# A change to a kernel

A Trainium2 kernel in raw Bass. Each change is traced through the code before it is run; then its result is given, and at the end why.

## The inputs

From the reference program:

~~~python
D_MODEL = 1024
BATCH = 1
SEQ = 1024
DEPTH = 1
MIX_DIM = D_MODEL
RWKV_HEADS = 8
RWKV_HEAD_DIM = 64
RWKV_DIM = RWKV_HEADS * RWKV_HEAD_DIM
LORA_W = 64
LORA_A = 64
LORA_G = 128
DIFF_HEADS = 4
DIFF_HEAD_DIM = 64
DIFF_DIM = DIFF_HEADS * 2 * DIFF_HEAD_DIM
RWKV_COLS = 3 * RWKV_DIM + LORA_W + LORA_A + LORA_G
DIFF_COLS = 3 * DIFF_DIM
IN_COLS = RWKV_COLS + DIFF_COLS
Q_BLOCK = 128
D_FF = 2816
CONV_WIDTH = 3
DECAY_SCALE = math.exp(-0.5)
RWKV_LN_EPS = 64e-5
NORM_EPS = 1e-6
SUBLN_EPS = 1e-5
NEG_INF = -1e30
CHUNK = 64
HEAD_DIM = 64
H_FOX = 8
H_CHK = 8
W_FOX = H_FOX * HEAD_DIM
W_CHK = H_CHK * HEAD_DIM
LEFT_CHUNKS = 8
MAX_REL = 128
N_REL = 2 * MAX_REL + 1
N_BRANCH = 2
D_FF_2 = 4 * D_MODEL
EPS = 1e-6
NEG = -1e30
N_IN = 3 * W_FOX + H_FOX + 3 * W_CHK + N_BRANCH * D_MODEL
SPLITS = tuple(np.cumsum([W_FOX, W_FOX, W_FOX, H_FOX, W_CHK, W_CHK, W_CHK]).tolist())
_drawn_inputs = setup_inputs
def setup_inputs(seed=0):
    out = dict(first_inputs(seed))
    for name, value in second_inputs(seed + 1).items():
        if name != "x":
            out[name + "_2"] = value
    return out
def setup_inputs(seed=0):
    import zlib
    import numpy as np
    out = dict(_drawn_inputs(seed))
    spreads = {}
    factors = {'k_k': 8.0,
     'ln_x_b': 5.452,
     'lambda_q1': 8.0,
     'conv_b': 3.24,
     'norm1_2': 8.0,
     'rel_bias_2': 3.632,
     'norm2_2': 4.076,
     'final_norm_2': 2.673}
    for name, (base, spread) in spreads.items():
        noise = np.random.default_rng([zlib.crc32(name.encode()), seed]).standard_normal(out[name].shape)
        drawn = base * np.exp(spread * noise) if base else spread * noise
        out[name] = __import__('jax').numpy.asarray(drawn.astype(out[name].dtype))
    for name, factor in factors.items():
        out[name] = (out[name] * factor).astype(out[name].dtype)
    return out
~~~

## The kernel

This version passes the check below. Parts that the changes do not touch are left out, as marked.

~~~python
import math
from contextlib import ExitStack
import numpy as np
import concourse.bass as bass
from concourse import mybir
F32 = mybir.dt.float32
F32R = mybir.dt.float32r
ALU = mybir.AluOpType
ACT = mybir.ActivationFunctionType
AX_X = mybir.AxisListType.X
P = 128
T = 1024
# ... lines 13 to 16 left out
RWKV_TILES = 4
RWKV_HEAD = 64
LORA = 64
DIFF_HEADS = 4
# ... lines 21 to 65 left out
class Steps:
    def __init__(self, sem, names):
        self.sem, self.names, self.at = sem, names, 0
        self.index = {name: k for k, name in enumerate(names)}
        assert len(self.index) == len(names)
    def start(self, eng):
        eng.sem_inc(self.sem, len(self.names))
    def done(self, instruction, name):
        assert self.names[self.at % len(self.names)] == name, (name, self.names[self.at % len(self.names)])
        self.at += 1
        instruction.then_inc(self.sem, 1)
    def wait(self, eng, name, j):
        eng.wait_ge(self.sem, j * len(self.names) + (len(self.names) + self.index[name] + 1))
    def wait_last(self, eng, names, j):
        if names:
            self.wait(eng, max(names, key=self.index.get), j)
    def wait_iterations(self, eng, j):
        eng.wait_ge(self.sem, j * len(self.names) + len(self.names))
def build_program(nc, a, out):
    ctx = ExitStack()
    with ctx:
# ... lines 87 to 90 left out
        def sem(name):
            return ctx.enter_context(nc.semaphore(name))
        def dram(name, shape):
            return nc.dram_tensor(name, shape, F32, kind="Internal").ap()
        xh = at("xh", 0, [P, KT, T], F32R)
        xl = at("xl", 32, [P, KT, T], F32R)
# ... lines 97 to 178 left out
        kk = at("kk", 176, [P, T])
        kb = at("kb", 180, [P, T])
# ... lines 181 to 199 left out
        pc = at("pc", 200.75, [P, 2 * TT])
        rk_heads = at("rk_heads", 205.125, [P, RWKV_TILES, 2])
        pc_diag = at("pc_diag", 44, [P, 2 * TT, CHUNK])
        y_mix = at("y_mix", 140, [P, T])
# ... lines 204 to 280 left out
        def split_hi(act, n, s, first=False):
            act.wait_ge(w_loaded[s], 8 * (n - s) + 16)
            if not first:
                act.wait_ge(mm_done, n - 1)
            nc.scalar.activation(wh[:, s, :, :], wraw[:, s, :, :], ACT.Copy).then_inc(w_hi, 1)
        def split_lo(pool, n, s, first=False):
            pool.wait_ge(w_hi, n + 1)
            nc.gpsimd.tensor_tensor(wl[:, s, :, :], wraw[:, s, :, :], wh[:, s, :, :].bitcast(F32),
                                    ALU.subtract).then_inc(w_lo, 1)
        def unit_products(pe, n, s, ready=None, first=False, x=None, before=None):
            hi, lo = x or (xh, xl)
# ... lines 292 to 294 left out
            for kt in range(KT):
# ... lines 296 to 299 left out
                mm = three_products(2 * s, wh[:, s, kt, :], wl[:, s, kt, :], hi[:, kt, :], lo[:, kt, :],
# ... lines 301 to 369 left out
        def prep_act(act, r, q, gain, ready):
            kt, tile = r % KT, src_first[r % 4] if r < KT else src[:, r % 2, :]
            act.wait_ge(ready[0], ready[1])
            nc.scalar.activation(xh[:, kt, :], tile, ACT.Identity, scale=col(gain, kt)).then_inc(x_hi, 1)
            square_act(act, q, tile)
        def prep_dve(dve, r, q, gain, sums=False):
            kt, tile = r % KT, src_first[r % 4] if r < KT else src[:, r % 2, :]
            dve.wait_ge(x_hi, r + 1)
            nc.vector.scalar_tensor_tensor(out=xl[:, kt, :], in0=tile, scalar=col(gain, kt),
                                           in1=xh[:, kt, :].bitcast(F32), op0=ALU.mult, op1=ALU.subtract)\
# ... lines 380 to 391 left out
        def paced_units(pe, n, s, r0, q0, k):
            def products(u, kt):
                t = (s + u) % 2
                return three_products(2 * t, wh[:, t, kt, :], wl[:, t, kt, :], xh[:, kt, :], xl[:, kt, :],
# ... lines 396 to 412 left out
        lora_ready = sem("lora_ready")
        gl_ready = sem("gl_ready")
        lora_w_ready = sem("lora_w_ready")
        rkv_ready = sem("rkv_ready")
        gate_w_ready = sem("gate_w_ready")
        masks = sem("masks")
        lora_act = sem("lora_act")
        rk_heads_ready = sem("rk_heads_ready")
        NBLK = TT
        SQUARINGS = 5
        UNIT = 6 * KT
        MASKS = 15
        ROWS = [slice(0, CHUNK), slice(CHUNK, P)]
        pre_pe = Steps(sem("pre_pe"), ["d0", "i0", "d1", "i1"])
        pre_norm = Steps(sem("pre_norm"), ["n0", "n1"])
# ... lines 428 to 435 stand in the diff
        sc_act = Steps(sem("sc_act"), ["tA0", "tA1"])
        sc_dve = Steps(sem("sc_dve"), ["SB00", "SB01", "SB10", "SB11", "SN0", "SN1"])
        rw_pe = Steps(sem("rw_pe"), ["M00", "N00", "M01", "N01", "tV0", "tV1", "N10", "N11", "bonus", "M10", "M11", "W10", "W11",
                                     "N20", "N21", "M20", "M21", "W20", "W21", "N30", "N31", "M30", "M31", "W30",
                                     "W31", "N40", "N41", "SK0", "W40", "W41", "SK1", "W50", "W51", "AV0", "AV1",
                                     "tB0", "tB1", "tK0", "tK1", "X00", "X10", "X01", "X11", "KV", "Phi0", "Phi1", "G",
                                     "Psi"] + [f"S{c}" for c in range(1, 9)] + ["YL"] +
                      [f"S{c}" for c in range(9, 15)] + ["YS"])
        rw_act = Steps(sem("rw_act"), ["m00", "n00", "m01", "n01", "tV0", "tV1", "n10", "n11", "bonus", "m10", "m11",
                                       "n20", "n21", "m20", "m21", "n30", "n31", "m30", "m31", "n40", "n41",
                                       "AV0", "AV1", "tB0", "tB1", "tK0", "tK1", "X00", "X10", "X01", "X11"] +
                       [f"S{c}" for c in range(15)])
        rw_dve = Steps(sem("rw_dve"), ["U10", "V11", "U11", "U20", "V21", "U21", "U30", "V31", "U31", "SK00", "SK01",
                                       "U40", "V41", "U41", "SK10", "SK11", "U50", "U51", "Phi0", "Phi1", "G0", "G1",
                                       "Y0", "Y1"])
        rw_pool = Steps(sem("rw_pool"), ["I0", "I1", "pcI", "bv"])
        out_pe = Steps(sem("out_pe"), ["tY0", "tY1", "gate0", "gate1"])
# ... lines 453 to 458 stand in the diff
        def rkv_of(j, k):
            return rkv[:, k, :] if j else rkv0[k][:, :]
        def lora_bank(j, k):
            return 3 + 4 * k if j else k
        def norm_bank(j, h):
            return 2 + 4 * h if j else 4 + h
        def prepare_pe(pe, j, what):
            mm = nc.tensor.matmul
            if what == "lora0" or what == "lora1":
                h = int(what[-1])
                half = slice(h * HALF, (h + 1) * HALF)
                if h == 0:
                    pe.wait_ge(lora_w_ready, 32 * j + 32)
                if h == 0 and j:
                    rw_act.wait(pe, "bonus", j - 1)
                elif h == 1:
# ... lines 475 to 478 left out
                elif h == 1:
                    pre_act.wait(pe, "a0", j)
                pre_pe.done(mm(ps[:, lora_bank(j, 1), :], lora_w[64:128, :], wa[64:128, half], start=True, stop=True), f"i{h}")
            else:
# ... lines 483 to 485 left out
                for h in range(2):
                    pre_norm.done(mm(ps[:, norm_bank(j, h), :], headones[:, :], kk[:, h * HALF:(h + 1) * HALF], start=True,
                                   stop=True), f"n{h}")
        def scores_of_block(pe, j, b):
            if b == 0:
                pre_dve.wait(pe, "Bt", j)
                if j:
                    rw_dve.wait(pe, "G1", j - 1)
            elif b == 4 and j == 0:
# ... lines 495 to 535 left out
        def level_pe(pe, j, l, what):
# ... lines 537 to 543 left out
            elif what == "W":
# ... lines 545 to 578 left out
        def out_bank(j):
            return 3 if j == RWKV_TILES - 1 else 1
        def turn_out_pe(pe, j):
            out_dve.wait(pe, "norm", j)
            for h in range(2):
                for i in range(4):
                    ins = nc.tensor.transpose(ps[:, out_bank(j) + 4 * h, i * P:(i + 1) * P], yb[:, 4 * h + i, :, :],
                                              ident[:, :])
                out_pe.done(ins, f"tY{h}")
        def gate_pe(pe, j):
            pe.wait_ge(gate_w_ready, 16 * j + 16)
            out_act.wait(pe, "ln1", j)
            for h in range(2):
                out_pe.done(nc.tensor.matmul(ps[:, out_bank(j) + 4 * h, :], gate_w[:, :],
                                             gl[:, h * HALF:(h + 1) * HALF], start=True, stop=True), f"gate{h}")
        def out_first(pe, tiles):
            n = U_OUT
# ... lines 596 to 603 stand in the diff
            if kt == 3:
                mm.then_inc(mm_done, 1)
        def x_products_pe(pe, j, hh, g):
            for i in range(4):
                b = 4 * g + i
                for r in range(2):
                    ins = tile64(ps[ROWS[r], 4 * hh + g, i * P:(i + 1) * P], mm_um[ROWS[r], hh, b, 0, :],
                                 mm_av[ROWS[r], b, hh, :, :], start=True, stop=True)
            rw_pe.done(ins, f"X{hh}{g}")
        def local_outputs_pe(pe, j, b):
            for part in range(2):
                for hh in range(2):
                    for r in range(2):
                        left, right = ((mm_sb[ROWS[r], hh, b, 1, :], mm_x[ROWS[r], hh, b, 1, :]) if part == 0 else
                                       (mm_sk[ROWS[r], hh, b, 1, :], v_t[ROWS[r], b, ROWS[hh]]))
# ... lines 619 to 622 left out
        def rwkv_pe(pe, j):
            last = j == RWKV_TILES - 1
# ... lines 625 to 631 left out
            for b in range(NBLK):
                ins = nc.tensor.matmul(ps[:, 3, 2 * b:2 * b + 2], (rkv[:, 0, :] if j else kk)[:, b * P:(b + 1) * P], rk_heads[:, j, :],
# ... lines 634 to 647 left out
            pre_dve.wait(pe, "Kt", j)
# ... lines 649 to 718 left out
            for c in range(1, 15):
# ... lines 720 to 727 left out
                elif not last:
# ... lines 729 to 747 left out
        def prepare_act(act, j, what):
            if what[:4] == "lora":
                h = int(what[-1])
                half = slice(h * HALF, (h + 1) * HALF)
                if h == 0:
                    pre_dve.wait(act, "A", j - 1)
# ... lines 754 to 757 left out
            elif what == "ksq":
                act.wait_ge(rkv_ready, 48 * j + 48)
                pre_dve.wait(act, "Bt", j - 1)
                pre_root.done(fn_act(kk[:, :], rkv_of(j, 1), ACT.Square, scale=col("k_k", j)), "ksq")
            elif what == "root":
                for h in range(2):
                    pre_norm.wait(act, f"n{h}", j)
                    pre_root.done(fn_act(kb[:, h * HALF:(h + 1) * HALF], ps[:, norm_bank(j, h), :], ACT.Sqrt), f"r{h}")
            else:
                pre_dve.wait(act, "pc", j - 1)
# ... lines 768 to 799 left out
        def square_out_act(act, j):
            out_dve.wait(act, "center", j)
            out_act.done(fn_act(y_sq[:, :, :, :], yb[:, :, :, :], ACT.Square), "square")
        def root_out_act(act, j):
            out_dve.wait(act, "var", j)
            out_act.done(fn_act(y_rs[:, :, :], y_rs[:, :, :], ACT.Sqrt, bias=small[:, 1:2], scale=1.0 / CHUNK), "root")
        def ln_act(act, j):
            for h in range(2):
                out_pe.wait(act, f"tY{h}", j)
                out_act.done(fn_act(y_mix[:, h * HALF:(h + 1) * HALF], ps[:, out_bank(j) + 4 * h, :], ACT.Identity,
                                    bias=col("ln_x_b", j), scale=col("ln_x_w", j)), f"ln{h}")
        def hi_act(act, j):
            out_dve.wait(act, "gate1", j)
            out_act.done(fn_act(xh[:, j, :], y_mix[:, :], ACT.Copy), "hi")
        def rwkv_act(act, j):
            last = j == RWKV_TILES - 1
# ... lines 816 to 870 left out
        def prepare_dve(dve, j, what):
            tt, stt = nc.vector.tensor_tensor, nc.vector.scalar_tensor_tensor
            done = pre_dve.done
            k = rkv_of(j, 1)
            if what == "sum":
                pre_act.wait(dve, "w1", j)
                pre_act.wait(dve, "Pi", j - 1)
                pre_sum.done(nc.vector.tensor_tensor_scan(css[:, :], chunk_mask[:, :], sg[:, :], 0.0, ALU.mult, ALU.add), "css")
                pre_sum.wait(dve, "css", j)
                pre_sum.done(tt(sg[:, :], css[:, :], sg[:, :], ALU.subtract), "cp")
            elif what == "clamp":
                pre_root.wait(dve, "r1", j)
                done(nc.vector.tensor_scalar(kb[:, :], kb[:, :], 1e-12, None, ALU.max), "clamp")
                pre_dve.wait(dve, "clamp", j)
            elif what[:2] == "rc":
                part = kb[:, int(what[2]) * (T // 4):(int(what[2]) + 1) * (T // 4)]
                done(nc.vector.reciprocal(part, part), what)
            elif what == "keys":
                pre_dve.wait(dve, "rc3", j)
                pre_norm.wait(dve, "n1", j)
                done(stt(out=kk[:, :], in0=k, scalar=col("k_k", j), in1=kb[:, :], op0=ALU.mult, op1=ALU.mult), "kk")
                pre_dve.wait(dve, "kk", j)
                pre_act.wait(dve, "a1", j)
                done(tt(kb[:, :], kk[:, :], iclr[:, :], ALU.mult), "kb")
            elif what == "mixed":
                pre_dve.wait(dve, "kb", j)
                done(nc.vector.tensor_scalar(iclr[:, :], iclr[:, :], 1.0, col("k_a", j), ALU.subtract, ALU.mult), "ka")
                pre_dve.wait(dve, "ka", j)
                done(stt(out=k, in0=iclr[:, :], scalar=1.0, in1=k, op0=ALU.add, op1=ALU.mult), "km")
            elif what == "decayed":
                pre_act.wait(dve, "Pp", j)
                rw_pe.wait(dve, "SK1", j - 1)
                rw_dve.wait(dve, "G1", j - 1)
                done(stt(out=ar[:, :, 0, :], in0=blocks(kk[:, :]), scalar=-1.0, in1=blocks(sg[:, :]), op0=ALU.mult,
# ... lines 905 to 910 stand in the diff
                done(tt(ktl[:, :], k, dec_inv[:, :], ALU.mult), "Kt")
                rw_pool.wait(dve, "pcI", j - 1)
                done(nc.vector.tensor_copy(pc[:, 0:T // CHUNK], dec[:, CHUNK - 1:T:CHUNK]), "pc")
        def scores_dve(dve, j):
            tt = nc.vector.tensor_tensor
            both = causal2[:, :, :].unsqueeze(1).broadcast_to([P, 4, 2, CHUNK])
            for g in range(2):
                sc_pe.wait(dve, f"SB{g}", j)
                for hh in range(2):
                    bank = ps[:, 4 * hh + 2 * g, :].rearrange("p (b k c) -> p b k c", b=4, k=2)
                    sc_dve.done(tt(mm_sb[:, hh, 4 * g:4 * g + 4, :, :], bank, both, ALU.mult), f"SB{g}{hh}")
        def strict_scores_dve(dve, j):
            sc_pe.wait(dve, "SN", j)
            for hh in range(2):
                bank = ps[:, 3 + 4 * hh, :].rearrange("p (b c) -> p b c", b=NBLK)
# ... lines 926 to 949 left out
        def gate_dve(dve, j):
            for h in range(2):
                out_pe.wait(dve, f"gate{h}", j)
                out_act.wait(dve, f"ln{h}", j)
                part = slice(h * HALF, (h + 1) * HALF)
                out_dve.done(nc.vector.tensor_tensor(y_mix[:, part], ps[:, out_bank(j) + 4 * h, :], y_mix[:, part], ALU.mult),
                             f"gate{h}")
        def center_dve(dve, j):
# ... lines 958 to 963 left out
            out_dve.done(tt(yb[:, :, :, :], yb[:, :, :, :],
                            y_mean[:, :, :].unsqueeze(3).broadcast_to([P, NBLK, 2, CHUNK]), ALU.subtract), "center")
# ... lines 966 to 968 left out
        def var_dve(dve, j):
            out_act.wait(dve, "square", j)
            out_dve.done(nc.vector.tensor_reduce(y_rs[:, :, :], y_sq[:, :, :, :], AX_X, ALU.add), "var")
        def scale_dve(dve, j):
            out_act.wait(dve, "root", j)
# ... lines 974 to 978 left out
        def rwkv_dve(dve, j):
            tt = nc.vector.tensor_tensor
            last = j == RWKV_TILES - 1
# ... lines 982 to 986 left out
            if j == 0:
                for s in range(2):
                    dve.wait_ge(stage_stored[s], STAGES1)
                prepare_dve(dve, 0, "ends")
# ... lines 991 to 993 left out
            if not last:
                prepare_dve(dve, j + 1, "sum")
# ... lines 996 to 999 left out
            if not last:
                prepare_dve(dve, j + 1, "clamp")
                prepare_dve(dve, j + 1, "rc0")
            level_dve(dve, j, 5)
            if not last:
                prepare_dve(dve, j + 1, "rc1")
                prepare_dve(dve, j + 1, "rc2")
            if j:
                gate_dve(dve, j - 1)
            if not last:
                prepare_dve(dve, j + 1, "rc3")
                prepare_dve(dve, j + 1, "keys")
            for r in range(2):
                rw_pe.wait(dve, f"Phi{r}", j)
                rw_pool.wait(dve, "pcI", j)
                rw_dve.done(tt(mm_phi[:, r:2 * NBLK:2, :], ps[:, 2 + 4 * r, :].rearrange("p (b c) -> p b c", b=NBLK),
                               pc_diag[:, r:2 * NBLK:2, :], ALU.add), f"Phi{r}")
            rw_pe.wait(dve, "G", j)
            for r in range(2):
# ... lines 1019 to 1026 stand in the diff
            rw_pool.wait(dve, "bv", j)
            for hh in range(2):
                rw_dve.done(tt(yb[:, :, hh, :], ps[:, 1 + 4 * hh, :].rearrange("p (b c) -> p b c", b=NBLK),
                               yb[:, :, hh, :], ALU.add), f"Y{hh}")
            if last:
# ... lines 1032 to 1037 stand in the diff
            rw_pe.wait(pool, "tK1", j - 1)
            pre_dve.wait(pool, "Bt", j)
            pre_pool.done(tt(chunks(bhc), chunks(bt), ends, ALU.mult), "Bh")
            pre_dve.wait(pool, "Kt", j)
            pre_pool.done(tt(chunks(khc), chunks(ktl), ends, ALU.mult), "Kh")
        def prepare_pool(pool, j):
            tt = nc.gpsimd.tensor_tensor
            if j:
# ... lines 1046 to 1052 stand in the diff
            out_pool.done(nc.gpsimd.tensor_tensor(xl[:, j, :], y_mix[:, :], xh[:, j, :].bitcast(F32), ALU.subtract),
                          "lo")
        def rwkv_pool(pool, j):
            tt = nc.gpsimd.tensor_tensor
            rw_pe.wait(pool, "YS", j - 1)
            for hh in range(2):
                sc_dve.wait(pool, f"SB1{hh}", j)
                rw_pool.done(tt(mm_um[:, hh, :, 0, :], mm_sb[:, hh, :, 0, :],
                                head_ident[:, :].unsqueeze(1).broadcast_to([P, NBLK, CHUNK]), ALU.add), f"I{hh}")
            if j == 0:
                for s in range(2):
                    pool.wait_ge(stage_stored[s], STAGES1)
                key_ends_pool(pool, 0)
            pre_dve.wait(pool, "pc", j)
            rw_dve.wait(pool, "Phi1", j - 1)
            rw_pool.done(tt(pc_diag[:, :, :], head_ident[:, :].unsqueeze(1).broadcast_to([P, 2 * NBLK, CHUNK]),
                            pc[:, :].unsqueeze(2).broadcast_to([P, 2 * NBLK, CHUNK]), ALU.mult), "pcI")
            rw_act.wait(pool, "bonus", j)
            out_pe.wait(pool, "tY1", j - 1)
            rw_pool.done(tt(yb[:, :, :, :], v_t[:, :, :].rearrange("p b (h c) -> p b h c", h=2),
                            bonus[:, :, :].unsqueeze(3).broadcast_to([P, NBLK, 2, CHUNK]), ALU.mult), "bv")
            if j:
# ... lines 1075 to 1082 stand in the diff
        lam_pe = sem("lam_pe")
        HEADS1, FIRST1 = DIFF_HEADS, 12
        ORDER1 = [*range(14, 26), 12, 13, 0, 4, 8, 1, 5, 9, 2, 6, 10, 3, 7, 11]
        THREE1 = [[12], [12], [12], [12], [12, 12], [12, 12], [12, 12], [12, 12]]
        LEAD1, TAIL1 = [12, 12], [24, 12, 12, 12, 12, 48]
        BEGIN1 = [6, 6, 6, 6]
        FILL1 = [[[0], [6], [6], [6], *THREE1[4:]], [[6], *THREE1[1:]], [[6], *THREE1[1:]],
                 [[6], *THREE1[1:6], [6, 6], [6, 6]]]
        def groups1(n):
            return range(n // 4 + 1)
        def unit_ends1():
            ends, made = {}, sum(LEAD1)
            for b in range(HEADS1):
                made += BEGIN1[b]
                for n in range(TT):
# ... lines 1098 to 1104 left out
        ENDS1 = unit_ends1()
# ... lines 1106 to 1159 left out
        d1_pe, d1_act, d1_dve = (Steps(sem(name), names)
# ... lines 1161 to 1174 left out
        def stage1_free(eng, u):
            if u == 0:
                eng.wait_ge(src_stored[1], 16 * 4)
            elif u >= 2 and u - 2 < 8:
                eng.wait_ge(hl1_lo, u - 1)
            elif u >= 2:
                eng.wait_ge(stage_stored[u % 2], 16 * ((u - 2 - 8) // 2 + 1))
        def d1_program_pe(pe):
# ... lines 1183 to 1185 left out
            def fill(count):
                for _ in range(count):
                    u, k = divmod(made[0], UNIT)
                    n = FIRST1 + u
# ... lines 1190 to 1195 left out
                    x = (xh, xl, xh)[part]
# ... lines 1197 to 1205 left out
            def scores(b, n):
# ... lines 1207 to 1210 left out
                elif b:
# ... lines 1212 to 1241 left out
            def output(b, n):
# ... lines 1243 to 1248 left out
                elif b:
# ... lines 1250 to 1257 left out
            pe.wait_ge(evac_done, FIRST1)
# ... lines 1259 to 1295 left out
        def d1_program_act(act):
# ... lines 1297 to 1335 left out
            for b in range(HEADS1):
# ... lines 1337 to 1340 left out
                for n in range(TT):
                    if n == 1 and b:
                        root(b - 1)
                    d1_pe.wait(act, f"t{b}{n}0", 0)
                    if n >= 2:
                        d1_pe.wait(act, f"o{b}{n - 2}", 0)
                    elif b:
                        d1_pe.wait(act, f"o{b - 1}{TT - 2 + n}", 0)
                    size = min(n + 1, 4) * P
                    d1_act.done(fn(pt1[:, n % 2, 0:size], ps[:, 4, 0:size], ACT.Copy), f"pt{b}{n}0")
                    if n in (2, 3) and b:
                        output(b - 1, n - 2)
                    if n == 5 and b:
                        store(b - 1)
                    if n + 1 < TT:
                        scale(b, n + 1)
                    if n + 2 < TT:
# ... lines 1358 to 1368 stand in the diff
            output(b, 0)
            output(b, 1)
            act.wait_ge(lora_ready, 16)
            nc.scalar.activation(wa[0:64, :], wa[0:64, :], ACT.Tanh).then_inc(lora_act, 1)
            store(b)
            prepare_act(act, 0, "ksq")
            split_hi(act, IN_TILES - 1, 1)
            prepare_act(act, 0, "root")
            prepare_act(act, 0, "lora0")
            prepare_act(act, 0, "lora1")
            act.wait_ge(gl_ready, 16)
            nc.scalar.activation(gl[:, :], gl[:, :], ACT.Sigmoid).then_inc(lora_act, 1)
            split_hi(act, IN_TILES, 0)
            prepare_act(act, 0, "decays")
        def d1_program_dve(dve):
# ... lines 1384 to 1424 left out
            def low(b, h):
                d1_act.wait(dve, f"ot{b}{h}", 0)
                d1_dve.done(stt(out=ost1_lo[:, h, :], in0=ps[:, 4, :], scalar=small[:, 4:5],
                                in1=ost1[:, h, :].bitcast(F32), op0=ALU.mult, op1=ALU.subtract), f"lo{b}{h}")
            def evac(u):
                dve.wait_ge(mm_done, FIRST1 + u + 1)
                if u == 13:
                    dve.wait_ge(parked1_stored, 32 * HEADS1)
                elif u == 12:
                    d1_pe.wait(dve, f"o{HEADS1 - 1}{TT - 1}", 0)
                elif u:
# ... lines 1436 to 1441 left out
            def shift(count=None):
                for u in shifts[:count]:
                    tile = ORDER1[FIRST1 + u]
                    dve.wait_ge(evac_done, FIRST1 + u + 1)
                    dve.wait_ge(shift_done, 1)
                    if u < 12:
                        nc.vector.tensor_tensor(diff_t[:, :], shifted[:, 0:T], shifted[:, 1:T + 1], ALU.subtract)\
                            .then_inc(shift_done, 1)
                    else:
# ... lines 1451 to 1454 left out
                        nc.vector.tensor_tensor(diff_t[:, 1:T], of[:, 0:T - 1], of[:, 1:T], ALU.subtract)\
# ... lines 1456 to 1466 left out
            for b in range(HEADS1):
# ... lines 1468 to 1472 left out
                for n in range(TT):
# ... lines 1474 to 1490 left out
                    shift()
                    for u in ENDS1.get((b, n), ()):
                        evac(u)
                    if n == TT - 1 and b + 1 < HEADS1:
                        slope(b + 1)
                        maxima(b + 1, 0)
            b = HEADS1 - 1
            output(b, TT - 1)
            shift()
            normed(b)
            low(b, 0)
            low(b, 1)
            evac(11)
            shift()
            for what in ("clamp", "rc0", "rc1", "rc2", "rc3", "sum"):
# ... lines 1506 to 1514 stand in the diff
        def d1_loads(sp, b):
            if b:
                d1_pe.wait(sp, f"s{b - 1}{TT - 1}", 0)
                d1_pe.wait(sp, f"tv{b - 1}1", 0)
            for to, of, m, to_half, of_half in ((qs1, qk1_hi, 0, 0, 0), (qs1, qk1_lo, 0, 1, 0), (qs1, qk1_lo, 1, 0, 1),
                                                (qs1, qk1_hi, 1, 1, 1), (kh1, qk1_hi, 0, 0, 0), (kh1, qk1_hi, 0, 1, 0),
                                                (kh1, qk1_hi, 1, 0, 1), (kh1, qk1_hi, 1, 1, 1)):
                tile = b if to is qs1 else 4 + b
                sp.dma_start(to[ROWS[to_half], m, :].bitcast(F32), of[tile][ROWS[of_half], :]).then_inc(d1_loaded, 16)
            sp.dma_start(kl1[:, :].bitcast(F32), qk1_lo[4 + b]).then_inc(d1_loaded, 16)
            sp.dma_start(vraw1[:, :], proj1[22 + b]).then_inc(d1_loaded, 16)
        def d1_program_sp(sp):
            for b in range(HEADS1 + 1):
                for n in range(TT if b < HEADS1 else 1):
                    if n == 5 and b + 1 < HEADS1:
                        d1_loads(sp, b + 1)
                    if b == HEADS1 - 1 and n == TT - 1:
# ... lines 1532 to 1537 left out
                        for k in (1, 0, 2):
                            sp.dma_start(rkv0[k][:, :], proj1[RWKV_TILES * k]).then_inc(rkv_ready, 16)
                    for u in ENDS1.get((b, n), ()):
                        if u + 3 < 16:
                            load_w(sp, FIRST1 + u + 3, (u + 3) % 2, source1(FIRST1 + u + 3))
                        sp.wait_ge(stage_ready, u + 1)
                        sp.dma_start(proj1[ORDER1[FIRST1 + u]], stage1[:, u % 2, :]).then_inc(stage_stored[u % 2], 16)
        def d1_reload(sp):
            last = RWKV_TILES - 1
# ... lines 1547 to 1550 left out
            pre_dve.wait(sp, "Kt", last)
            for t in range(3):
                load(t, 0, xh)
            rw_pe.wait(sp, "YS", last)
            for t in range(2):
                load(t, 1, xl)
            out_dve.wait(sp, "var", last)
            for t in range(2, 4):
                load(t, 1, xl)
            out_pe.wait(sp, "tY1", last)
            load(3, 0, xh)
# ... lines 1562 to 1603 left out
        def a2_names():
            pe, act, dve = ["tv00", "s00", "tv01", "s01"], ["vt00", "vt01", "ex000", "ex001"], ["mx000", "mx001"]
            for b in range(PAIRS):
# ... lines 1607 to 1611 left out
                for n in range(TT):
# ... lines 1613 to 1620 left out
                    if n == 0 and b:
                        dve.append(f"xl{b - 1}1")
                    for m in range(2):
                        pe += [f"t{b}{n}{m}{g}" for g in groups_of(b, n)]
                        copies = [f"pt{b}{n}{m}{g}" for g in groups_of(b, n)]
                        if m and n == 5:
                            copies.insert(1, f"xl{b}0")
# ... lines 1628 to 1641 left out
            dve.append(f"xl{PAIRS - 1}1")
            return pe, act, dve
        a2_pe, a2_act, a2_dve = (Steps(sem(name), names)
# ... lines 1645 to 1666 left out
        def stage_free(eng, u):
# ... lines 1668 to 1670 left out
            elif of_qk(u - 2):
# ... lines 1672 to 1681 left out
        def a2_program_pe(pe):
# ... lines 1683 to 1685 left out
            def fill(count):
                for _ in range(count):
# ... lines 1688 to 1695 left out
                    x = (xh, xl, xh)[part]
# ... lines 1697 to 1707 left out
            def scores(b, n):
# ... lines 1709 to 1712 left out
                elif b:
# ... lines 1714 to 1744 left out
            def outputs(b, pair):
# ... lines 1746 to 1749 left out
                if pair == 0 and b:
                    a2_dve.wait(pe, f"xl{b - 1}1", 0)
                elif pair == 2:
                    a2_dve.wait(pe, f"xl{b}0", 0)
                for kb in range(old[0], new[-1] + 1):
                    lo = 0 if kb in old else P
                    hi = 2 * P if kb in new else P
                    at_ = pair % 2 * 2 * P
                    for m in range(2):
                        ins = mm(ps[ROWS[m], 5, at_ + lo:at_ + hi], vt2[b % 2][:, kb, ROWS[m]],
                                 pt2[:, pair % 2, kb, m, lo:hi], start=kb == old[0], stop=True, skip_group_check=True)
# ... lines 1761 to 1793 left out
        def a2_program_act(act):
# ... lines 1795 to 1808 left out
            def output(b, h):
# ... lines 1810 to 1813 left out
                else:
                    to = xh[:, b, h * HALF:(h + 1) * HALF]
                a2_act.done(fn(to, ps[:, 5, :], ACT.Copy), f"ot{b}{h}")
            def store(b, h):
# ... lines 1818 to 1820 left out
                a2_dve.wait(act, f"xl{b}{h}", 0)
# ... lines 1822 to 1824 left out
            for b in range(PAIRS):
# ... lines 1826 to 1828 left out
                for n in range(TT):
# ... lines 1830 to 1840 left out
                    for part in range(2):
                        for u in UNIT_ENDS.get((b, n, part), ()):
                            split_hi(act, U_GATES + u + 2, (U_GATES + u) % 2)
# ... lines 1844 to 1870 left out
        def a2_program_dve(dve):
# ... lines 1872 to 1897 left out
            def low(b, h):
                a2_act.wait(dve, f"ot{b}{h}", 0)
                if b < PAIRS - 1:
                    dve.wait_ge(parked_stored[h], 32 * b)
                    lo, hi = ost_lo[:, h, :], ost[:, h, :]
                else:
                    part = slice(h * HALF, (h + 1) * HALF)
                    lo, hi = xl[:, b, part], xh[:, b, part]
                a2_dve.done(nc.vector.tensor_tensor(lo, ps[:, 5, :], hi.bitcast(F32), ALU.subtract), f"xl{b}{h}")
            def gate_lo(u):
# ... lines 1908 to 1910 left out
                nc.vector.tensor_tensor(wl[:, n % 2, :, :], wraw[:, n % 2, :, :], wh[:, n % 2, :, :].bitcast(F32),
                                        ALU.subtract).then_inc(w_lo, 1)
# ... lines 1913 to 1918 left out
            for b in range(PAIRS):
                maxima(b, 1)
                for n in range(TT):
# ... lines 1922 to 1935 left out
                    for u in UNIT_ENDS.get((b, n, 0), ()):
# ... lines 1937 to 1943 left out
                    evicts += UNIT_ENDS.get((b, n, 1), ())
# ... lines 1945 to 1952 left out
                    lows = [u for part in range(2) for u in UNIT_ENDS.get((b, n, part), ())]
# ... lines 1954 to 1982 left out
        def a2_program_sp(sp):
            for b in range(PAIRS):
                for n in range(TT):
# ... lines 1986 to 1989 left out
                    for part in range(2):
                        for u in UNIT_ENDS.get((b, n, part), ()):
# ... lines 1992 to 1996 left out
            for t in range(PAIRS - 1):
                for h in range(2):
                    sp.wait_ge(parked_stored[h], 32 * (t + 1))
                sp.dma_start(xh[:, t, :].bitcast(F32), parked[t, 0]).then_inc(park_loaded[t], 16)
                sp.dma_start(xl[:, t, :].bitcast(F32), parked[t, 1]).then_inc(park_loaded[t], 16)
# ... lines 2002 to 2047 left out
        def post_norm(dve, k, post_gain, r0, q0, pre_gain):
            dve.wait_ge(spread_done, 2 * k + 2)
            post_scale(dve, 0)
            for kt in range(KT):
# ... lines 2052 to 2056 left out
                else:
                    dve.wait_ge(added, KT * (k + 1))
                    dve.wait_ge(x_hi, r0 + kt)
                    nc.vector.tensor_scalar(xh[:, kt, :], src[:, kt % 2, :], col(pre_gain, kt), None, ALU.mult)\
# ... lines 2061 to 2085 left out
        def split_down_lo(pool, d):
            pool.wait_ge(d_hi, d + 1)
            nc.gpsimd.tensor_tensor(dl[:, :, :], draw[:, :, :], dh[:, :, :].bitcast(F32), ALU.subtract)\
# ... lines 2089 to 2093 left out
        def split_last_lo(pool, d):
            pool.wait_ge(d_hi, d + 1)
            nc.gpsimd.tensor_tensor(dl_last[:, :, :], draw[:, :, :], dh_last[:, :, :].bitcast(F32), ALU.subtract)\
# ... lines 2097 to 2102 left out
        def down_products(pe, steps, c, d, par, hi=None, lo=None, behind=False):
            hi, lo = hi or dh, lo or dl
            pe.wait_ge(d_lo, d + 2)
            steps.wait(pe, "l1", c)
            for m in range(KT):
                down_bank_free(pe, d, m, behind)
                if behind and m == KT - 1:
                    mm = half_products(pe, 4 + 2 * (m % 2),
                                       [(hi[:, kt, m * P:(m + 1) * P], lo[:, kt, m * P:(m + 1) * P],
                                         fh[:, par, kt, :], fl[:, par, kt, :]) for kt in range(2)])
                for kt in range(0 if behind and m == KT - 1 else 2):
                    mm = three_products(4 + 2 * (m % 2), hi[:, kt, m * P:(m + 1) * P], lo[:, kt, m * P:(m + 1) * P],
                                        fh[:, par, kt, :], fl[:, par, kt, :], kt == 0, kt == 1)
                mm.then_inc(down_done, 1)
        def token_products(pe, steps, c, d, par, hi=None, lo=None, behind=False):
            hi, lo = hi or dh, lo or dl
            pe.wait_ge(d_lo, d + 2)
            steps.wait(pe, "l1", c)
            for m in range(TT):
                down_bank_free(pe, d, m, behind)
                t = slice(m * P, (m + 1) * P)
                for kt in range(2):
                    mm = three_products(4 + 2 * (m % 2), fh[:, par, kt, t], fl[:, par, kt, t], hi[:, kt, :],
                                        lo[:, kt, :], kt == 0, kt == 1)
                mm.then_inc(down_done, 1)
        def turn_residual(pe, kt):
# ... lines 2129 to 2132 left out
            elif kt == 1:
# ... lines 2134 to 2189 left out
        ff1_act = Steps(sem("ff1_act"), [f"{x}{t}" for t in range(2) for x in ("cg", "cv", "ge", "h")])
        ff1_dve = Steps(sem("ff1_dve"), [f"{x}{t}" for t in range(2) for x in ("ag", "bg", "av", "bv", "m", "l")])
        ff2_act = Steps(sem("ff2_act"), [f"h{t}" for t in range(2)])
        ff2_dve = Steps(sem("ff2_dve"), [f"{x}{t}" for t in range(2) for x in ("r", "l")])
        def ff1_dve_chunk(dve, c, par, d=None, last=None):
            for t in range(2):
# ... lines 2196 to 2232 left out
                ff1_dve.done(nc.vector.tensor_tensor(fl[:, par, t, :], cb[:, 1, :],
                                                     fh[:, par, t, :].bitcast(F32), ALU.subtract), f"l{t}")
# ... lines 2235 to 2237 left out
        def ff1_act_chunk(act, c, par, last=False, begun=False):
            for t in range(2):
                if t and not last:
                    split_down_hi(act, c)
                for r, x in enumerate("gv"):
# ... lines 2243 to 2245 left out
                    if k or not begun:
                        split_hi(act, n + 2, r)
# ... lines 2248 to 2264 left out
        def ff2_dve_chunk(dve, c, par, d=None, last=None):
            for t in range(2):
# ... lines 2267 to 2284 left out
                ff2_dve.done(nc.vector.tensor_tensor(fl[:, par, t, :], cb[:, 1, :],
                                                     fh[:, par, t, :].bitcast(F32), ALU.subtract), f"l{t}")
# ... lines 2287 to 2289 left out
        def ff2_act_chunk(act, c, par, last=False, first=False):
            for t in range(2):
# ... lines 2292 to 2294 left out
                if not last:
                    split_hi(act, n + 2, (U_UP2 + t) % 2)
# ... lines 2297 to 2307 left out
        def _(sp):
# ... lines 2309 to 2316 left out
            for n in range(2, FIRST1 + 3):
# ... lines 2318 to 2322 left out
                if n == FIRST1 + 1:
# ... lines 2324 to 2335 left out
            def rwkv_loads(j):
                if j >= 2:
                    pre_dve.wait(sp, "Kt", j - 1)
                    rw_pe.wait(sp, "bonus", j - 1)
                for k in range(3):
                    sp.dma_start(rkv[:, k, :], proj1[RWKV_TILES * k + j]).then_inc(rkv_ready, 16)
# ... lines 2342 to 2351 left out
            for j in range(1, RWKV_TILES):
# ... lines 2353 to 2357 left out
            gate_weights(RWKV_TILES - 1)
# ... lines 2359 to 2458 left out
        def _(pool):
# ... lines 2460 to 2493 left out
            nc.gpsimd.tensor_tensor(rk_heads[:, :, :],
                                    headones[:, 0:P:CHUNK].unsqueeze(1).broadcast_to([P, RWKV_TILES, 2]),
                                    col("r_k", 0, RWKV_TILES).unsqueeze(2).broadcast_to([P, RWKV_TILES, 2]), ALU.mult)\
# ... lines 2497 to 2506 left out
            for n in range(2, IN_TILES + 1):
                split_lo(pool, n, n % 2)
                c = n - 2
                if c < 8:
                    pool.wait_ge(hl1_hi, c + 1)
                    if c >= 2:
                        pool.wait_ge(lo1_stored[c % 2], 16 * (c // 2))
                    nc.gpsimd.tensor_tensor(ls1[:, c % 2, :], stage1[:, c % 2, :], hs1[:, c % 2, :].bitcast(F32),
                                            ALU.subtract).then_inc(hl1_lo, 1)
            prepare_pool(pool, 0)
            for j in range(RWKV_TILES):
                rwkv_pool(pool, j)
                if j == 0:
                    split_lo(pool, IN_TILES + 1, 1)
            for n in range(U_OUT + 2, U_UP + 2):
                split_lo(pool, n, n % 2)
            pool.wait_ge(x_lo, 16)
            for k in range(2, 6):
# ... lines 2525 to 2530 stand in the diff
                for k in range(2, 6):
                    if k == 4:
                        split_down_lo(pool, c)
                    split_lo(pool, U_UP + 4 * c + k, k % 2)
            for k in range(2, 6):
                split_lo(pool, U_UP + 4 * (DOWN1 - 1) + k, k % 2)
            split_last_lo(pool, DOWN1 - 1)
            split_lo(pool, U_QKV2 + 1, (U_QKV2 + 1) % 2)
            pool.wait_ge(x_lo, 24)
            nc.gpsimd.memset(fa_ones[:, :], 1.0).then_inc(fa_set, 1)
            pool.wait_ge(rel_loaded, 16)
            nc.gpsimd.memset(rel[:, 0:REL - N_REL + 1], 0.0).then_inc(fa_set, 1)
            nc.gpsimd.memset(rel[:, REL:REL_ROW], 0.0).then_inc(fa_set, 1)
            pool.wait_ge(fa_set, 3)
# ... lines 2545 to 2551 left out
            for u in range(QKV2):
                split_lo(pool, U_QKV2 + 2 + u, (U_QKV2 + u) % 2)
                if of_qk(u):
# ... lines 2555 to 2558 left out
                    nc.gpsimd.tensor_tensor(ls[:, u % 2, :], stage[:, u % 2, :], hs[:, u % 2, :].bitcast(F32),
                                            ALU.subtract).then_inc(hl_lo, 1)
# ... lines 2561 to 2569 left out
        def _(act):
            for steps in (pre_act, pre_root, sc_act, rw_act, out_act, d1_act, a2_act, ff1_act,
# ... lines 2572 to 2578 left out
            split_hi(act, 0, 0, first=True)
            for kt in range(KT):
                s = kt % 2
                if kt == 4:
                    split_hi(act, 1, 1, first=True)
# ... lines 2584 to 2589 left out
            for u in range(FIRST1):
                s = u % 2
                split_hi(act, u + 2, s)
# ... lines 2593 to 2603 left out
            for j in range(RWKV_TILES):
                rwkv_act(act, j)
                if j == 0:
                    split_hi(act, IN_TILES + 1, 1)
            for kt in range(KT):
                n = U_OUT + kt
                if kt < KT - 1:
                    split_hi(act, n + 2, n % 2)
# ... lines 2612 to 2620 left out
            split_hi(act, U_UP + 1, 1)
            post_norm_act(act, 0, 8, 16, "ln_ffn_pre")
            stat_root_act(act, 2)
            split_hi(act, U_UP + 2, 0)
# ... lines 2625 to 2636 left out
            split_hi(act, U_FA + 2, U_FA % 2)
            rstd_copy_act(act, 4)
            split_hi(act, U_QKV2 + 2, U_QKV2 % 2)
# ... lines 2640 to 2648 left out
            for u in range(QKV2):
                k = u % 2
                if u:
                    split_hi(act, U_QKV2 + 2 + u, (U_QKV2 + k) % 2)
# ... lines 2653 to 2663 left out
            for m in range(KT):
# ... lines 2665 to 2668 left out
                split_hi(act, n + 2, n % 2)
                act.wait_ge(merged_done, m + 1)
                nc.scalar.activation(xh2[:, m, :], merged[:, m % 2, :], ACT.Copy).then_inc(m_hi, 1)
            for kt in range(KT):
                n = U_OUT2 + kt
                split_hi(act, n + 2, n % 2)
# ... lines 2675 to 2686 left out
        def _(pe):
# ... lines 2688 to 2695 left out
            for kt in range(KT + 2):
# ... lines 2697 to 2706 left out
                if k >= 0:
# ... lines 2708 to 2711 left out
                    mm = three_products(0, wh[:, 0, k, :], wl[:, 0, k, :], xh[:, k, :], xl[:, k, :], k == 0, k == KT - 1)
# ... lines 2713 to 2715 left out
            for n in range(2, FIRST1):
# ... lines 2717 to 2722 left out
            for j in range(RWKV_TILES):
# ... lines 2724 to 2730 left out
            half_products(pe, 2 * s, [(wh[:, s, kt, :], wl[:, s, kt, :], xh[:, kt, :], xl[:, kt, :])
# ... lines 2732 to 2758 left out
            for m in range(KT):
# ... lines 2760 to 2763 left out
                for kt in range(KT):
                    if m == 0 and kt < PAIRS - 1:
                        pe.wait_ge(park_loaded[kt], 32)
                    elif m == 0:
                        a2_dve.wait(pe, f"xl{PAIRS - 1}1", 0)
                    b = kt // 4
                    mm = three_products(4 * b + 2 * s, wh[:, s, kt, :], wl[:, s, kt, :], xh[:, kt, :], xl[:, kt, :],
# ... lines 2771 to 2802 left out
        def _(dve):
            for steps in (pre_dve, pre_sum, sc_dve, rw_dve, out_dve, d1_dve, a2_dve, ff1_dve,
# ... lines 2805 to 2822 left out
            nc.vector.scalar_tensor_tensor(out=lam_dots[:, 2:3], in0=lam_dots[:, 1:2], scalar=-LAM_INIT,
                                           in1=lam_dots[:, 0:1], op0=ALU.add, op1=ALU.subtract).then_inc(lam_dve, 1)
# ... lines 2825 to 2842 left out
            for u in range(FIRST1):
# ... lines 2844 to 2852 left out
            for j in range(RWKV_TILES):
# ... lines 2854 to 2890 left out
            nc.vector.tensor_tensor(fa[:, :], fa_abs[:, :], cneg[:, :], ALU.subtract).then_inc(fa_dve, 1)
# ... lines 2892 to 2898 left out
            for m in range(KT):
# ... lines 2900 to 2916 left out
                nc.vector.tensor_tensor(xl2[:, m, :], merged[:, m % 2, :], xh2[:, m, :].bitcast(F32),
                                        ALU.subtract).then_inc(m_lo, 1)
# ... lines 2919 to 2962 left out
~~~

## The check

Each version is built for the chip and then run in the instruction-level simulator with its race detector on. The run must end, and the outputs must be finite and agree with the reference within bounds. A version can fail by a data race, a semaphore race, a deadlock, NaN or inf, wrong values, a read of memory that it has not written, or a refusal by the build. The simulator fills memory that was never written with NaN and refuses most reads of bytes that still belong to an earlier tile.

## Change 1, to the kernel above

~~~diff
--- before.py
+++ after.py
@@ -428,8 +428,8 @@
         pre_act = Steps(sem("pre_act"), ["w0", "a0", "w1", "a1", "P", "Pi", "Pp"])
         pre_root = Steps(sem("pre_root"), ["ksq", "r0", "r1"])
         pre_sum = Steps(sem("pre_sum"), ["css", "cp"])
-        pre_dve = Steps(sem("pre_dve"), ["clamp", "rc0", "rc1", "rc2", "rc3", "kk", "kb", "ka", "km",
-                                         "A", "R", "Bt", "Kt", "pc"])
+        pre_dve = Steps(sem("pre_dve"), ["clamp", "rc0", "rc1", "rc2", "rc3", "kk", "kb", "A", "R", "Bt",
+                                         "ka", "km", "Kt", "pc"])
         pre_pool = Steps(sem("pre_pool"), ["Bh", "Kh"])
         pre_z = Steps(sem("pre_z"), ["z"])
         sc_pe = Steps(sem("sc_pe"), ["SB0", "SB1", "SN", "tA0", "tA1"])
@@ -453,6 +453,7 @@
         out_act = Steps(sem("out_act"), ["square", "root", "ln0", "ln1", "hi"])
         out_dve = Steps(sem("out_dve"), ["sum", "mean", "center", "var", "rr", "norm", "gate0", "gate1"])
         out_pool = Steps(sem("out_pool"), ["lo"])
+        last_lo = sem("last_lo")
         block = ctx.enter_context(nc.Block())
         def tile64(to, left, right, **kw):
             return nc.tensor.matmul(to, left, right, **kw)
@@ -596,8 +597,10 @@
             for kt in tiles:
                 if kt == 0:
                     pe.wait_ge(w_lo, n + 1)
-                if kt < RWKV_TILES:
+                if kt < RWKV_TILES - 1:
                     out_pool.wait(pe, "lo", kt)
+                elif kt == RWKV_TILES - 1:
+                    pe.wait_ge(last_lo, 1)
                 else:
                     pe.wait_ge(park1_loaded[kt - RWKV_TILES], 32)
                 mm = three_products(0, wh[:, n % 2, kt, :], wl[:, n % 2, kt, :], xh[:, kt, :], xl[:, kt, :], kt == 0, kt == 3)
@@ -905,6 +908,7 @@
                          op1=ALU.mult), "A")
                 done(tt(ar[:, :, 1, :], blocks(rkv_of(j, 0)), blocks(dec[:, :]), ALU.mult), "R")
                 pre_pool.wait(dve, "Kh", j - 1)
+                pre_dve.wait(dve, "kb", j)
                 done(tt(bt[:, :], kb[:, :], dec_inv[:, :], ALU.mult), "Bt")
             else:
                 pre_dve.wait(dve, "km", j)
@@ -1019,8 +1023,8 @@
                 rw_dve.done(tt(mm_g[:, :, ROWS[r]], ps[:, 4 * r, :].rearrange("p (b c) -> p b c", b=NBLK),
                                ar[:, :, 1, ROWS[r]], ALU.add), f"G{r}")
             if not last:
+                prepare_dve(dve, j + 1, "decayed")
                 prepare_dve(dve, j + 1, "mixed")
-                prepare_dve(dve, j + 1, "decayed")
                 scores_dve(dve, j + 1)
                 prepare_dve(dve, j + 1, "ends")
             rw_pe.wait(dve, "YS", j)
@@ -1032,6 +1036,9 @@
                 center_dve(dve, j)
                 norm_dve(dve, j)
                 gate_dve(dve, j)
+                out_act.wait(dve, "hi", j)
+                nc.vector.tensor_tensor(xl[:, j, :], y_mix[:, :], xh[:, j, :].bitcast(F32), ALU.subtract)\
+                    .then_inc(last_lo, 1)
         def key_ends_pool(pool, j):
             tt = nc.gpsimd.tensor_tensor
             ends = dec[:, CHUNK - 1:T:CHUNK].unsqueeze(2).broadcast_to([P, T // CHUNK, CHUNK])
@@ -1046,7 +1053,7 @@
                 key_ends_pool(pool, j)
                 pre_z.done(tt(rkv[:, 0, :], rkv[:, 0, :], rkv[:, 1, :], ALU.mult), "z")
             else:
-                pre_dve.wait(pool, "Bt", 0)
+                pre_dve.wait(pool, "km", 0)
                 pre_z.done(tt(kk[:, :], rkv_of(0, 0), rkv_of(0, 1), ALU.mult), "z")
         def lo_pool(pool, j):
             out_act.wait(pool, "hi", j)
@@ -1075,8 +1082,6 @@
                 lo_pool(pool, j - 1)
             if j < RWKV_TILES - 1:
                 prepare_pool(pool, j + 1)
-            else:
-                lo_pool(pool, j)
         lam_loaded = sem("lam_loaded")
         lam_dve = sem("lam_dve")
         lam_act = sem("lam_act")
@@ -1358,11 +1363,11 @@
                         exps(b, n + 2)
                     if n:
                         square(b, n - 1)
-                    for u in ENDS1.get((b, n), ()):
-                        split_hi(act, FIRST1 + u + 2, u % 2)
                     if n == TT - 1 and b + 1 < HEADS1:
                         values(b + 1)
                         exps(b + 1, 0)
+                    for u in ENDS1.get((b, n), ()):
+                        split_hi(act, FIRST1 + u + 2, u % 2)
             b = HEADS1 - 1
             square(b, TT - 1)
             root(b)
@@ -1506,9 +1511,9 @@
                 prepare_dve(dve, 0, what)
             evac(12)
             prepare_dve(dve, 0, "keys")
-            prepare_dve(dve, 0, "mixed")
             prepare_dve(dve, 0, "decayed")
             evac(13)
+            prepare_dve(dve, 0, "mixed")
             scores_dve(dve, 0)
             strict_scores_dve(dve, 0)
             shift()
@@ -2525,6 +2530,7 @@
                 if k == 4:
                     for kt in range(KT):
                         nc.gpsimd.memset(y[:, kt, :], 0.0).then_inc(y_zero, 1)
+                if k == 5:
                     split_down_lo(pool, 0)
                 split_lo(pool, U_UP + k, k % 2)
             with pool.Fori(1, DOWN1 - 1) as c:
~~~

### Trace

1. Hunks in order.
 - `pre_dve` names: A, R, Bt move ahead of ka, km.
 - New semaphore `last_lo`.
 - `out_first`: tile 3 waits on `last_lo` instead of `out_pool` "lo" 3.
 - "decayed" gains `pre_dve.wait(dve, "kb", j)` before Bt.
 - `rwkv_dve` runs "decayed", then "mixed".
 - DVE computes `xl[:, 3, :]` at the end of the last iteration.
 - `prepare_pool` j=0 waits "km", not "Bt".
 - `rwkv_pool` drops `lo_pool(pool, 3)`.
 - `d1_program_act` puts `values`/`exps(b+1, 0)` before `split_hi`.
 - `d1_program_dve` runs decayed, evac(13), mixed.
 - Pool moves `split_down_lo(0)` from k=4 to k=5.

2. Name order against calls. keys gives kk, kb; decayed gives A, R, Bt; mixed gives ka, km; ends gives Kt, pc. This matches the new list at j=0 (keys, decayed, evac(13), mixed, later "ends") and at j+1. The list still has 14 names, so the start credit of 14 still satisfies every wait at j=-1.

3. DVE self-dependencies. The Trainium skill warns that DVE's DRAIN does not make a same-engine read-after-write safe. A reads `kk`, and "keys" has already waited on "kk". A reads `sg` after the Pp wait. Bt reads `kb`, which is covered by the added wait. ka reads `iclr` and waits kb; km waits ka; Kt waits km. ktl's WAR against PE rests on the SK1 wait, still earlier in DVE order. No gap here.

4. Which waiters on A or Bt relied on km being earlier? Step value "A" drops from 10 to 8 and "Bt" from 12 to 10 in each round.
 - PE scores wait Bt and use bt and ar, both complete.
 - Pool Bh reads `bt` and `dec` only.
 - ksq(j) waits Bt j-1 and overwrites `kk`; kb and A, its DVE readers, precede Bt.
 - root(j) overwrites `kb`; Bt was its last reader.
 - z(0) reads `rkv_of(0, 1)`, which km rewrites. Its wait is now "km".
 - For j≥1, z follows `key_ends_pool`, which waits Kt.

5. Suspicion: lora ACT work waits `pre_dve.wait(act, "A", j - 1)` and a0/a1 write `iclr`, while ka/km of j-1 still use `iclr` after A. The "A" wait alone no longer protects it. Other path: a0 needs matmul i0 of round j, issued on PE after `rw_act.wait(pe, "bonus", j - 1)`. That ACT step follows PE "bonus" of j-1, whose operand is `(rkv[:, 0, :] if j else kk)`, the product z. The PE wait on `pre_z` is among left-out lines, but a matmul of z must follow z's write in the passing code. z(0) now follows km(0); z(j≥1) follows Kt. Hence a0(j) comes after km(j-1), through z. The w0 write of `sg` needs only A. Had the Pool wait stayed "Bt", this path would not have covered round 1; the "km" line closes that.

6. `rkv` reloads wait Kt j-1 and bonus, and `d1_reload` waits Kt 3; Kt still comes after every moved step. "decays" waits pc, the last name.

7. evac(13) before mixed. evac(13) needs unit 25's products, whose weights need `split_lo(25)`. Pool does n=2..26 before `prepare_pool(0)`, so Pool's km wait does not hold evac back. ACT's decays(0) was already needed before evac(13). No cycle. `iclr` and `rkv0[1]` now live across evac(13); their addresses are left out, and no printed line shows an overlap.

8. `last_lo`. DVE waits `out_act` "hi" 3; ACT "hi" waits gate1 3, so `y_mix` is complete and `xh[:, 3]` written. Three SBUF operands on full partitions are legal for DVE, and `low` in a2 writes `xl` on DVE likewise. `xl` tile 3 sits at 32 + 3·4 = 44 KiB, exactly `pc_diag` (16·64·4 B = 4 KiB). Its Pool write was ordered by DVE's pcI wait. Its readers Phi0/Phi1 end before PE's state work, YS, Y, norm, gate and hi, so this overwrite is ordered. PE waits `last_lo >= 1`, with one increment in total. Could ACT's hi(3) sit behind later DVE work? DVE's next work comes only after this loop, and ACT must issue hi inside `rwkv_act(3)` as nothing printed issues it after; lines 816 to 870 are left out.

9. Removed Pool lo(3). Its wait on hi and increment of `out_pool` go. The printed consumer is converted. Pool's next `split_lo(U_OUT + 2)` waits `w_hi`; `split_hi` there waits mm_done ≥ U_OUT+1, which follows tile 3's products and `last_lo`. Any unseen wait on "lo" 3 cannot be judged.

10. ACT reorder. Unit ends by hand (UNIT 48): start 24, begin 6, then fills give (0,3)=48, (0,5)=96, (0,7)=144; (1,3)=192, (1,5)=240, (1,7)=288; (2,3)=336, (2,5)=384, (2,7)=432. At (0,7), u=2 and the delayed call is `split_hi(16)`, unit 4's weights, needed only past 192. `values(1)`/`exps(1,0)` need head 1's start, whose fill at 150 uses unit 3; its weights were split at (0,5). DVE's evac(2) waits mm_done 15, independent of that split. SP's load of weight 17 reuses slot 1 of weight 15, already split. The same holds at (1,7) and (2,7). No cycle. Inner waits of `values` and `exps` are left out; only losing mm_done 15's implied order could matter, and no printed line relies on it.

11. Pool k=5. ACT chunk 0 issues `split_down_hi` before its two splits of t=1, U_UP+4 and U_UP+5. Pool now takes U_UP+4 first, then waits d_hi 1, then U_UP+5. ACT's splits wait mm_done of up-projection units, while PE's down products wait "l1" of the chunk, after its four units; thus they do not block U_UP+4. `dl` is written later than before, and PE still waits `d_lo`. The y memsets remain at k=4. A cycle would need SP to hold weight U_UP+4 behind d_lo of chunk 0; SP's lines are left out.

12. Weighing: no fault follows from the printed lines. The riskiest new access is the next round's a0 overwriting `iclr` after a weaker "A" wait, closed by `pre_dve.wait(pool, "km", 0)` and Kt through z and bonus. Residual risk lies in unseen `out_pool` waits and SP's load order. The forecast is that the version passes.

Verdict before the run: it passes the check (chance of passing: 80 in 100).

### Result

The version passed the check. It also gave the right result on a Trainium2 chip.

## Why change 1 passed

A near version failed with a data race:

~~~text
RaceCondition: Single-core race (core 0)
READ(kb_124) without proper synchronization with prior op WRITE(kb_124) which is DVE instruction #380, but this READ is only synchronized with DVE instructions through #379.
Prior Instruction I-18872 : DVE TensorTensor wait:S[pre_act]>=11 out=[dt.float32@kb_124_set:[[1024, 128], [1, 1024]]] in=[dt.float32@kk_123_set:[[1024, 128], [1, 1024]], dt.float32@iclr_119_set:[[1024, 128], [1, 1024]]] op=AluOpType.mult  update:S[pre_dve]++1
[cut]
~~~

From that version to this one:

~~~diff
--- before.py
+++ after.py
@@ -909,4 +909,5 @@
                 done(tt(ar[:, :, 1, :], blocks(rkv_of(j, 0)), blocks(dec[:, :]), ALU.mult), "R")
                 pre_pool.wait(dve, "Kh", j - 1)
+                pre_dve.wait(dve, "kb", j)
                 done(tt(bt[:, :], kb[:, :], dec_inv[:, :], ALU.mult), "Bt")
             else:
~~~

The order could most easily have broken at `done(tt(bt[:, :], kb[:, :], dec_inv[:, :], ALU.mult), "Bt")`, which reads the `kb` that DVE itself wrote in "keys".

Before the change "mixed" ran first, and its `pre_dve.wait(dve, "kb", j)` ahead of "ka" covered the later read. With "decayed" first, both in `rwkv_dve` and in `d1_program_dve`, that wait comes too late. The added `pre_dve.wait(dve, "kb", j)` before "Bt" takes its place.

The near version lacks only this line. Its message names the write of `kb` from `kk` and `iclr`, waiting `pre_act` >= 11. That is "a1" of round 0: 7 + 3 + 1. It is DVE #380, and the read is synchronized only through #379. This fits "kk", the last `pre_dve` step that "keys" waits for. The reader is cut from the message; "Bt" of round 0 is likely, as the differing line stands before it.

The rule comes from the Trainium skill and from the message: program order and DRAIN on the Vector engine do not make a same-engine read after write safe. A semaphore wait removes the hazard. The skill also measured that one intervening Vector instruction removes it on the chip, but the race detector counts only the synchronization: "A" and "R" stand between the write of `kb` and "Bt" and did not satisfy it. The added wait for round 0 asks for 14 + 6 + 1 = 21, which the `kb` write itself brings.

The trace in hindsight. The forecast was right. Step 3 decided it: "Bt reads `kb`, which is covered by the added wait", exactly the line whose absence raced. Step 12 called the `iclr` overwrite the riskiest access; no run shown here tests the Pool wait left at "Bt". 

Steps 5, 7, 8, 9, 10 and 11 rested partly on left-out lines: the PE wait on `pre_z`, buffer addresses, where ACT issues "hi", other waits on `out_pool`, the body of `unit_ends1`, and SP's load order. The pass settles these doubts for the simulator, and the right result on the chip shows no harm there.

To carry over. When steps on the Vector engine are reordered, check for each moved instruction which earlier `wait` covered its reads of that engine's own recent writes, and that such a wait still stands ahead of it in every caller.
